# A change to a kernel

A Trainium2 kernel in raw Bass. Each change is traced through the code before it is run; then its result is given, and at the end why.

## The inputs

From the reference program:

~~~python
D_MODEL = 1024
BATCH = 1
SEQ = 512
DEPTH = 1
HEAD_DIM = 64
GRID_W = 64
NA_HEADS = 8
NA_WIN_ROWS = 8
NA_WIN_COLS = 16
NA_QCOL_BLOCK = 16
NA_KCOL_BLOCK = NA_QCOL_BLOCK + NA_WIN_COLS
DIL_CONFIGS = ((128, 1), (512, 4), (2048, 16))
DIL_HEADS_PER_GROUP = 4
DIL_N_GROUPS = len(DIL_CONFIGS)
DIL_QBLOCK = 64
ROT_DIM = HEAD_DIM // 4
ROPE_THETA = 500000.0
NA_WIDTH = NA_HEADS * HEAD_DIM
DIL_WIDTH = DIL_N_GROUPS * DIL_HEADS_PER_GROUP * HEAD_DIM
DIL_OUT_WIDTH = DIL_HEADS_PER_GROUP * HEAD_DIM
IN_WIDTH = 3 * NA_WIDTH + 3 * DIL_WIDTH + 2 * D_MODEL
PEER_HEADS = 8
PEER_NKEYS = 128
PEER_NEXPERTS = PEER_NKEYS * PEER_NKEYS
PEER_QDIM = 256
PEER_TOPK = 16
PEER_CHUNK = 256
PLE_DIM = 256
RMS_EPS = 1e-6
DEPTH_2 = 2
CHUNK = 64
N_EVEN = (DEPTH_2 + 1) // 2
N_ODD = DEPTH_2 // 2
DIFF_HEADS = 4
DIFF_HEAD_DIM = 64
DIFF_V_DIM = 2 * DIFF_HEAD_DIM
DIFF_WIDTH = DIFF_HEADS * DIFF_V_DIM
Q_BLOCK = 128
POOL_WINDOWS = (2, 4, 8, 16)
POOL_GROUPS = len(POOL_WINDOWS)
def setup_inputs(seed=0):
    out = dict(first_inputs(seed))
    for name, value in second_inputs(seed + 1).items():
        if name != "x":
            out[name + "_2"] = value
    return out
def setup_inputs(seed=0):
    import zlib
    import numpy as np
    out = dict(_drawn_inputs(seed))
    spreads = {}
    factors = {'qk_norm_dil': 2.931,
     'norm_ple': 3.419,
     'norm_final_2': 8.08,
     'ab_lambda_2': 3.387,
     'ab_subln_2': 5.201,
     'gla_b_gk_2': 3.288,
     'gla_norm_2': 27.522,
     'norm_ffn_2': 3.887}
    for name, (base, spread) in spreads.items():
        noise = np.random.default_rng([zlib.crc32(name.encode()), seed]).standard_normal(out[name].shape)
        drawn = base * np.exp(spread * noise) if base else spread * noise
        out[name] = jnp.asarray(drawn.astype(out[name].dtype))
    for name, factor in factors.items():
        out[name] = (out[name] * factor).astype(out[name].dtype)
    return out
~~~

## The kernel

This version passes the check below. Parts that the changes do not touch are left out, as marked.

~~~python
from contextlib import ExitStack
import concourse.bass as bass
from concourse import mybir
import numpy as np
F32 = mybir.dt.float32
F32R = mybir.dt.float32r
U32 = mybir.dt.uint32
I32 = mybir.dt.int32
ACT = mybir.ActivationFunctionType
ALU = mybir.AluOpType
AX = mybir.AxisListType
P = 128
T = 512
D = 1024
DC = D // P
# ... lines 16 to 18 left out
RING = 4
# ... lines 20 to 27 left out
DIL0, DIFF0 = 16, 32
PH, NK, TOPK = 8, 128, 16
GB = 64
LAM_INIT = 0.8 - 0.6 * 1.0
CH = P
# ... lines 33 to 43 left out
T_QUERY = 62
T_U = 78
T_V = T_U + 128
T_PLE = T_V + 128
T_AB = T_PLE + 10
T_ABO = T_AB + 16
T_F0 = T_ABO + 8
T_GLA = T_F0 + 64
T_GLO = T_GLA + 24
T_F1 = T_GLO + 8
# ... lines 54 to 64 left out
H_CAT = 40
H_LO = 64
H_NORM = [0, 16, 24, 32, 48, 56, 72, 80]
H_PLAIN = H_NORM[4]
X_MIX = 8
X_PEER = X_MIX + 16 * DC
X_PLE = X_PEER + DC
X_AB = X_PLE + DC
X_F0 = X_AB + 4 * DC
X_GLA = X_F0 + DC
# ... lines 75 to 80 stand in the diff
C_POOL = 69
C_BGK = 73
C_GLAN = 77
C_EPS = 85
C_LAM = 96
C_END = 352
M_ID, M_D, M_256, M_128, M_64, M_ROT = range(6)
WHOLE = [T_GATE + 3 * o + 2 for o in range(DC)] + [T_PLE, T_PLE + 5]
def rounded(n):
    return n + 1 - sum(w <= n for w in WHOLE)
def ffn_tiles():
    order = [("u", j) for j in range(8)]
    for g in range(3):
# ... lines 94 to 101 stand in the diff
        qc = j * NB_COLS + np.arange(P) % NB_COLS
        kc = NA_START[j] + np.arange(NB_WIN)
        first = np.clip(qc - 8, 0, GW - 16)
        see[:, kind] = ((kc[None] >= first[:, None]) & (kc[None] < first[:, None] + 16))[:, None, :]
    return see.reshape(P, 3, GR * NB_WIN)
def constants():
    f = np.float32
    mats = np.zeros((P, 6, P), f)
    mats[:, M_ID] = np.eye(P)
    mats[:, M_D] = 1.0 / D
    mats[:, M_256] = 1.0 / 256
    mats[:, M_128] = 1.0 / P
# ... lines 114 to 153 left out
def program(nc, a, out, gates):
    with ExitStack() as ctx:
        sems = {}
        def S(name):
            if name not in sems:
                sems[name] = ctx.enter_context(nc.semaphore(name))
            return sems[name]
# ... lines 161 to 166 left out
        xT = sb("xT", [P, DC, T])
        hS = sb("hS", [P, 2, DC, T], F32R)
        ring_at = nc.sbuf_base
        ring = sb("ring", [P, RING, DC, P])
        rhigh = sb("rhigh", [P, RING, DC, P], F32R)
        mats = sb("mats", [P, 6, P])
        small = sb("small", [P, C_END])
# ... lines 174 to 180 stand in the diff
        pb = ctx.enter_context(nc.psum_tensor("pb", [P, 8, 512], F32))
        rlow = over(ring_at, 0, [P, RING, DC, P], F32R)
        def mat(n):
            return mats[:, n, :]
        def col(c):
            return small[:, c:c + 1]
        class Area:
            def __init__(self, at=0):
                self.at = at
            def take(self, *dims, dt=F32):
                size = int(np.prod(dims))
                if dt is F32R:
                    v = over(arena_at, self.at, [P, *dims], dt)
                    self.at += size
                    return v[tuple(slice(None) for _ in range(len(dims) + 1))]
                v = arena[:, self.at:self.at + size]
                self.at += size
                assert self.at <= ARENA, self.at
                if dt is not F32:
                    v = v.bitcast(dt)
                if len(dims) == 1:
                    return v
                names = "abcd"[:len(dims)]
                left = " ".join(names)
                return v.rearrange(f"p ({left}) -> p {left}", **dict(zip(names[1:], dims[1:])))
# ... lines 206 to 225 left out
        A.at = at_work
# ... lines 227 to 263 left out
        C.at = at_ch
# ... lines 265 to 271 left out
        F = Area()
        dq = F.take(4, T)
        dk = F.take(4, T)
        dv = F.take(4, T)
        du = F.take(4, T)
        dot = F.take(4, T)
        poolc = F.take(4, T)
        poolw = F.take(4, P)
        diffm = F.take(T)
        dsc = F.take(3, 2, T)
        dpt = F.take(2, T)
# ... lines 283 to 288 stand in the diff
        lq = G.take(GH, T)
        lk = G.take(GH, T)
        lv = G.take(TT, D)
        at_sg = G.at
# ... lines 293 to 295 left out
        at_lev = G.at
# ... lines 297 to 316 left out
        def _(sp):
            sp.dma_start(xT[:, :, :], a["xT"]).then_inc(S("x_in"), 16)
            sp.dma_start(mats[:, :, :], a["c_mats"]).then_inc(S("consts"), 16)
            sp.dma_start(small[:, :], a["small"]).then_inc(S("consts"), 16)
            def tile(n, src):
                if n >= RING:
                    sp.wait_ge(S("tile_done"), n - RING + 1)
# ... lines 324 to 385 left out
                sp.wait_ge(S("tile_done"), g * 16 + (n - RING + 1))
# ... lines 387 to 419 left out
            def ffn(layer, t0):
                src0 = (W_F0, W_F1)[layer]
                for i, (kind, j) in enumerate(ffn_tiles()):
                    tile(t0 + i, a["w"][src0 + j] if kind == "u" else down(layer, j // 8, j % 8))
# ... lines 424 to 437 left out
        def _(gp):
            def split(s, n, g=0, step=0):
                gp.wait_ge(S("w_high"), g * step + rounded(n))
                gp.tensor_tensor(rlow[:, s, :, :], ring[:, s, :, :], rhigh[:, s, :, :].bitcast(F32),
                                 ALU.subtract).then_inc(S("w_split"), 1)
# ... lines 443 to 467 left out
            for gi in range(4):
                gp.wait_ge(S("d_copied"), 16 + gi + 1)
                src = du[:, gi, :]
                for lvl in range(gi + 1):
# ... lines 472 to 474 left out
                    gp.tensor_tensor(d2[:, w:T], src[:, w:T], src[:, 0:T - w], ALU.add).then_inc(S("pool_a"), 1)
# ... lines 476 to 478 left out
                gp.tensor_tensor(src, src, poolc[:, gi, :], ALU.mult).then_inc(S("pool_b"), 1)
                gp.wait_ge(S("pool_b"), gi + 1)
                gp.tensor_tensor(du[:, gi, :], src, du[:, gi, :], ALU.subtract).then_inc(S("pooled"), 1)
# ... lines 482 to 486 left out
            for n in range(DC):
                gp.tensor_scalar(lg[:, n, :], lg[:, n, :], col(C_GLAN + n), None, ALU.mult).then_inc(S("lg_scaled"), 1)
            gp.wait_ge(S("lg_scaled"), 8)
            for c in range(NCH):
                gp.wait_ge(S("lo_copied"), c + 1)
                v = loT[:, :, c * CH:(c + 1) * CH]
                gp.tensor_tensor(v, v, lg[:, :, c * CH:(c + 1) * CH], ALU.mult).then_inc(S("lo_gated"), 1)
            splits(T_GLO + RING, T_END)
        @block.tensor
        def _(pe):
            mm = pe.matmul
            def three(dst, a_high, a_low, b_high, b_low, start, stop):
                mm(dst, a_high, b_high, start=start, stop=False)
                mm(dst, a_high, b_low, start=False, stop=False)
                return mm(dst, a_low, b_high, start=False, stop=stop)
            def slot(n):
                pe.wait_ge(S("w_split"), n + 1)
                return n % RING
# ... lines 505 to 526 stand in the diff
                slot(n + 1)
                s0 = n % RING
                dst = dst.rearrange("p (s o) -> p s o", o=P)
                for c in range(DC):
                    m = three(dst, h[0][:, c, tokens], h[1][:, c, tokens], rhigh[:, s0:s0 + 2, c, :],
                              rlow[:, s0:s0 + 2, c, :], c == 0, c == DC - 1)
                return m
# ... lines 534 to 540 stand in the diff
                        pe.wait_ge(S("qk_normed"), max(i - 3, 1))
                    linear(T_QKNA + i, QK_BANK[i % 4], hwait=0 if i == 0 else None)
                if 1 <= i <= 20:
# ... lines 544 to 546 left out
                    mm(pb[:, 2 + (i - 1) % 2, :], mat(M_64), sq[:, (i - 1) % 2, :], start=True, stop=True)\
# ... lines 548 to 555 left out
            for k, tile0 in enumerate((T_VD12, T_VD12 + 2, T_VA, T_VA + 2, T_VD0)):
# ... lines 557 to 569 left out
                pe.sem_inc(S("tile_done"), 2)
            def attention(n, s0, scores, turn, outp, beside=None):
                scores(0).then_inc(S("at_scores"), 1)
                for i in range(n + 2):
                    if i + 1 < n:
                        if i >= 1:
                            pe.wait_ge(S("at_max"), s0 + i)
                        scores(i + 1).then_inc(S("at_scores"), 1)
                    if 1 <= i <= n:
                        pe.wait_ge(S("at_prob"), s0 + i)
# ... lines 580 to 657 left out
                m.then_inc(S("tile_done"), 1)
# ... lines 659 to 664 left out
            for i in range(PH + 1):
                if i < PH:
                    for half in range(2):
                        if i >= 2:
                            pe.wait_ge(S("q_copied"), 2 * (i - 2) + half + 1)
                        linear(T_QUERY + 2 * i + half, (0, 6)[i % 2] + half,
                               hwait=H_NORM[1] if i == 0 and half == 0 else None)
# ... lines 672 to 691 left out
                m.then_inc(S("tile_done"), 1)
# ... lines 693 to 701 left out
                m.then_inc(S("tile_done"), 1)
# ... lines 703 to 733 left out
            for half in range(2):
# ... lines 735 to 742 left out
                m.then_inc(S("tile_done"), 1)
                for o in range(4):
                    if half == 1:
                        pe.wait_ge(S("e_sig"), o + 1)
                    linear(T_PLE + 5 * half + 1 + o, 4 + o, hwait=H_NORM[2] if half == 0 and o == 0 else None)
            norm(3)
            for i in range(8):
                if i >= 4:
                    pe.wait_ge(S("d_copied"), i - 3)
                linear(T_AB + i, i % 4, hwait=H_NORM[3] if i == 0 else None)
            for n in range(2 * TT):
                if n >= 4:
                    pe.wait_ge(S("d_copied"), 8 + n - 3)
                by_token(pb[:, 4 + n % 4, 0:2 * P], T_AB + 8 + 2 * (n // TT), tokens_of(n % TT))\
                    .then_inc(S("dv_done"), 1)
                if n % TT == TT - 1:
                    pe.wait_ge(S("dv_done"), n + 1)
                    pe.sem_inc(S("tile_done"), 2)
            pe.wait_ge(S("d_copied"), 16)
            def pool_in(i):
                j, r = divmod(i, 4)
                n = T_AB + 12 + j
                if r == 0:
                    slot(n)
                    if j >= 1:
                        pe.wait_ge(S("d_copied"), 16 + j)
# ... lines 769 to 771 left out
                if r == 3:
                    m.then_inc(S("tile_done"), 1)
# ... lines 774 to 779 left out
            def diff_turn(s):
                i, h = divmod(s, 4)
                if s >= 2:
                    pe.wait_ge(S("at_pt"), DIFF0 + s - 1)
                for b in range(i + 1):
                    m = pe.transpose(pb[:, 4 + s % 2, b * P:(b + 1) * P], dsc[:, s % 3, 0, b * P:(b + 1) * P],
                                     mat(M_ID))
                return m
            def diff_out(s):
                i, h = divmod(s, 4)
# ... lines 790 to 820 stand in the diff
                        down(t0 + i, 128 + 32 * layer + j // 8 * 8, x0 + j, j // 8 % 2)
            ffn(4, 0, T_F0, X_AB)
            norm(5)
            for i in range(8):
                if i >= 4:
                    pe.wait_ge(S("l_copied"), i - 3)
                linear(T_GLA + i, i % 4, hwait=H_NORM[5] if i == 0 else None)
            pe.wait_ge(S("gkw_split"), 2)
            for c in range(DC):
                m = three(pb[0:16, 4, :], gkwh[:, c, :], gkwl[:, c, :], hS[:, 0, c, :], hS[:, 1, c, :],
                          c == 0, c == DC - 1)
            m.then_inc(S("gk_low"), 1)
            for n in range(4 * TT):
# ... lines 834 to 843 left out
                if n % TT == TT - 1:
                    pe.wait_ge(S("lv_done"), n + 1)
                    pe.sem_inc(S("tile_done"), 2)
# ... lines 847 to 853 left out
            for n in range(NL + 1):
# ... lines 855 to 863 left out
                for t in range(TT):
                    for h in range(GH):
                        at = slice(h * T + t * P, h * T + (t + 1) * P)
# ... lines 867 to 874 left out
            def local(c):
                if c >= 2:
                    pe.wait_ge(S("lo_copied"), c - 1)
                for h in range(GH):
                    for v in range(2):
                        at = (h % 2 * 2 + v) * CH
# ... lines 881 to 892 left out
            for c in range(NCH):
# ... lines 894 to 905 left out
                for h in range(GH):
                    for v in range(2):
                        at = (h % 2 * 2 + v) * CH
# ... lines 909 to 913 left out
            def glo_half(o, half):
                w = slot(T_GLO + o)
                at = slice(half * 2 * CH, (half + 1) * 2 * CH)
                for c in range(DC):
                    if half == 0:
                        pe.wait_ge(S("h_done"), H_LO + 2)
                    elif c % 2 == 0:
                        pe.wait_ge(S("h_done"), H_LO + 5 + c // 2)
                    m = three(pb[:, o, at], rhigh[:, w, c, :], rlow[:, w, c, :], hS[:, 0, c, at], hS[:, 1, c, at],
                              c == 0, c == DC - 1)
                if half == 1:
                    m.then_inc(S("tile_done"), 1)
# ... lines 926 to 928 left out
            for o in range(DC):
                if o < 4:
                    glo_half(o, 1)
# ... lines 932 to 944 stand in the diff
                for m in range(made[0], n + 1):
                    if m not in WHOLE:
                        part(m % RING, 16 * (m // RING + 1))
                made[0] = max(made[0], n + 1)
# ... lines 949 to 976 stand in the diff
                    sc.wait_ge(S("tile_done"), T_QKNA + i + 1)
                    if i >= 2:
                        sc.wait_ge(S("qk_ms"), i - 1)
                    sc.activation(sq[:, i % 2, :], pb[:, QK_BANK[i % 4], :], ACT.Square).then_inc(S("qk_sq"), 1)
                if i >= 1:
# ... lines 982 to 988 left out
                    sc.activation(std[:, j % 2, :], pb[:, 2 + j % 2, :], ACT.Sqrt,
                                  bias=col(C_EPS + 1) if query else eps,
                                  scale=64.0 if query else 1.0).then_inc(S("qk_std"), 1)
                if 2 <= i < 18:
                    e, c = divmod(i - 2, DC)
                    if i == 2:
                        sc.wait_ge(S("h_done"), 8)
# ... lines 996 to 1007 left out
            def attention(n, s0, exp, pt, beside=None):
                for i in range(n + 1):
                    if i < n:
                        sc.wait_ge(S("at_neg"), s0 + i + 1)
                        exp(i).then_inc(S("at_exp"), 1)
                    if i >= 1:
                        sc.wait_ge(S("at_turned"), s0 + i)
                        if i >= 3:
                            sc.wait_ge(S("at_pv"), s0 + i - 2)
# ... lines 1017 to 1019 left out
            def na_exp(s):
                for e in range(2):
                    v = sc1n[:, s % 3, e * 256:(e + 1) * 256]
                    m = sc.activation(v, v, ACT.Exp, bias=st1[:, s % 2, 2 + e:3 + e],
                                      accum_out=st1[:, s % 2, 4 + e:5 + e])
# ... lines 1025 to 1034 left out
            for o in range(DC + 1):
                if o < DC:
                    for e in range(2):
                        parts(T_GATE + 3 * o + e + 3)
                        sc.wait_ge(S("tile_done"), T_GATE + 3 * o + e + 1)
                        if o >= 2:
                            sc.wait_ge(S("gated"), o - 1)
                        sc.activation(sig[:, o % 2, e, :], pb[:, (o % 2) * 4 + e, :], ACT.Sigmoid)\
                            .then_inc(S("sig_done"), 1)
                if o >= 1:
# ... lines 1045 to 1053 stand in the diff
                        parts(T_QUERY + 2 * i + half + 3)
                        sc.wait_ge(S("tile_done"), T_QUERY + 2 * i + half + 1)
                        if i >= 2:
                            sc.wait_ge(S("s_done"), i - 1)
# ... lines 1058 to 1066 left out
            def gelu(k):
                parts(T_U + k + 3)
                sc.wait_ge(S("tile_done"), T_U + k + 1)
# ... lines 1070 to 1072 left out
            def act_high(e, half, k, g=0, step=0):
                sc.wait_ge(S("e_raw"), g * step + (e + 1))
                sc.activation(actS[:, half, 0, k, :], std[:, k % 2, :], ACT.Copy).then_inc(S("e_high"), 1)
# ... lines 1076 to 1087 left out
            for q in range(T // 4):
# ... lines 1089 to 1092 left out
                t0 = 4 * q % GB
                src = pb[:, 4 + q % 4, :].rearrange("p (t i) -> p i t", i=P)
                sc.activation(gbuf[:, b % 2, :, t0:t0 + 4], src, ACT.Copy).then_inc(S("gb_copied"), 1)
# ... lines 1096 to 1103 left out
            with sc.Fori(0, 7) as g:
                for r in range(16):
                    if r % 8 == 0:
                        sc.wait_ge(S("tile_done"), g * 16 + (T_V + r))
# ... lines 1108 to 1110 left out
            made[0] = T_V + 115
            for r in range(112, NK):
                if r < 120:
                    if r == 112:
# ... lines 1115 to 1136 stand in the diff
                    sc.wait_ge(S("e_act"), e - 1)
                    sc.activation(std[:, j % 2, :], ga[:, j % 2, :], ACT.Square).then_inc(S("e_raw"), 1)
                    if k >= 1:
# ... lines 1140 to 1159 stand in the diff
                dst = dq[:, i, :] if i < 4 else dk[:, i - 4, :]
                sc.activation(dst, pb[:, i % 4, :], ACT.Copy, scale=0.125 if i < 4 else 1.0)\
                    .then_inc(S("d_copied"), 1)
            for n in range(2 * TT):
                if n % TT == 0:
                    parts(T_AB + 8 + 2 * (n // TT) + 3)
                sc.wait_ge(S("dv_done"), n + 1)
                h = n // TT * 2 * P
                sc.activation(dv[:, n % TT, h:h + 2 * P], pb[:, 4 + n % 4, 0:2 * P], ACT.Copy)\
                    .then_inc(S("d_copied"), 1)
            parts(T_AB + 15)
            sc.wait_ge(S("lam_dot"), 1)
            sc.activation(lam[:, 2:4], lam[:, 0:2], ACT.Exp).then_inc(S("lam_exp"), 1)
            def pool_in(i):
                if i >= 6 and i % 4 == 2:
                    parts(T_ABO + i // 4 - 1)
                if i >= 4 and i % 4 == 0:
# ... lines 1177 to 1182 stand in the diff
                    v = dsc[:, s % 3, e, 0:w]
                    m = sc.activation(v, v, ACT.Exp, bias=st2[:, s % 2, 2 + e:3 + e],
                                      accum_out=st2[:, s % 2, 4 + e:5 + e])
                return m
            attention(16, DIFF0, diff_exp,
# ... lines 1188 to 1211 stand in the diff
                dst2 = lq[:, i, :] if i < 4 else lk[:, i - 4, :]
                sc.activation(dst2, pb[:, i % 4, :], ACT.Copy, scale=float(P ** -0.5) if i < 4 else 1.0)\
                    .then_inc(S("l_copied"), 1)
# ... lines 1215 to 1225 left out
            for h in range(GH):
                sc.activation(lz[:, h, :], pb[:, h, :], ACT.Abs, bias=col(C_BGK + h)).then_inc(S("lz_a"), 1)
            sc.wait_ge(S("lz_a"), 4)
            lzf = lz.rearrange("p h t -> p (h t)")
            sc.activation(lzf, lzf, ACT.Exp, scale=-1.0).then_inc(S("lz_a"), 1)
            sc.wait_ge(S("lz_a"), 5)
            sc.activation(lzf, lzf, ACT.Ln, bias=col(C_EPS + 3)).then_inc(S("lz_c"), 1)
# ... lines 1233 to 1250 left out
            for n in range(NL + 1):
                if n + 1 < NL:
                    level_exp(n + 1)
                sc.wait_ge(S("tile_done"), T_GLA + 16 + n + 1)
# ... lines 1255 to 1263 left out
            def high_piece(i):
                c, n0, n1 = pieces[i]
                at = slice(c * CH, (c + 1) * CH)
                high(H_LO + i, hS[:, 0, n0:n1, at], loT[:, n0:n1, at])
            for c in range(NCH):
# ... lines 1269 to 1272 left out
                sc.activation(lsq, src, ACT.Square).then_inc(S("lo_sq"), 1)
# ... lines 1274 to 1276 left out
                    sc.wait_ge(S("lo_scaled"), c - 1)
                sc.activation(rstd[:, c % 2, :], pb[:, 4 + c % 2, :], ACT.Sqrt, bias=eps).then_inc(S("lo_std"), 1)
                if c >= 1 and c < 3:
# ... lines 1280 to 1287 stand in the diff
                ve.wait_ge(S("std_done"), k + 1)
                ve.reciprocal(rstd[:, 0, :], std[:, 0, :]).then_inc(S("rstd_done"), 1)
                ve.wait_ge(S("rstd_done"), k + 1)
                if k == 7:
                    for c in range(DC):
                        ve.scalar_tensor_tensor(xT[:, c, :], xT[:, c, :], col(C_GAIN + 8 * k + c), rstd[:, 0, :],
                                                ALU.mult, ALU.mult).then_inc(S("final_done"), 1)
                    return
                split(H_NORM[k],
# ... lines 1297 to 1307 stand in the diff
                        if c >= 2:
                            ve.wait_ge(S("h_done"), h0 + c - 1)
                        write(c, tmp[:, c % 2, :]).then_inc(S("h_raw"), 1)
                    if c >= 1:
                        ve.wait_ge(S("h_high"), h0 + c)
                        ve.tensor_tensor(dst[:, 1, chunk(c - 1), :], tmp[:, (c - 1) % 2, :],
                                         dst[:, 0, chunk(c - 1), :].bitcast(F32), ALU.subtract).then_inc(S("h_done"), 1)
            norm(0)
            ve.wait_ge(S("rope_in"), 16)
            for i in range(22):
                if i < 20:
                    ve.wait_ge(S("qk_std"), i + 1)
                    if i == 0:
                        ve.wait_ge(S("h_done"), 8)
                    ve.reciprocal(rstd[:, i % 2, :], std[:, i % 2, :]).then_inc(S("qk_rstd"), 1)
# ... lines 1323 to 1385 left out
            def na_prob(s):
                ve.reciprocal(st1[:, s % 2, 6:8], st1[:, s % 2, 4:6]).then_inc(S("at_rsum"), 1)
# ... lines 1388 to 1407 left out
            def dil_prob(s):
                ve.reciprocal(st1[:, s % 2, 6:7], st1[:, s % 2, 4:5]).then_inc(S("at_rsum"), 1)
# ... lines 1410 to 1417 left out
            ve.wait_ge(S("at_out"), DIL0 + 16)
            def merge(o, to):
                b0 = (o % 2) * 4
                ve.wait_ge(S("tile_done"), T_GATE + 3 * o + 3)
                ve.wait_ge(S("sig_done"), 2 * o + 2)
                ve.tensor_tensor(mt[:, o % 2, :, :], pb[:, b0 + 2:b0 + 4, :], sig[:, o % 2, :, :], ALU.mult)\
                    .then_inc(S("gated"), 1)
                ve.wait_ge(S("gated"), o + 1)
                return ve.tensor_tensor(to, mt[:, o % 2, 0, :], mt[:, o % 2, 1, :], ALU.add)
            split(H_MIX, merge, sq, lambda c: c, mS)
            def add_x(c, bank):
# ... lines 1429 to 1436 stand in the diff
            norm(1)
            for i in range(PH):
                s1 = ssb[:, i, :, :]
# ... lines 1440 to 1442 left out
                for f in range(8):
                    m = ve.max(top[:, f, 0:8], s1[:, f, :])
                m.then_inc(S("tk_max"), 1)
                ve.wait_ge(S("tk_max"), 4 * i + 1)
                for f in range(8):
                    ve.max_index(tix[:, f, 0:8], top[:, f, 0:8], s1[:, f, :])
# ... lines 1449 to 1525 left out
            for t in range(T):
# ... lines 1527 to 1532 left out
                ve.tensor_scalar(oh1[:, t % 8, :], iota, chT[:, 0, t:t + 1], chT[:, 2, t:t + 1],
                                 ALU.is_equal, ALU.mult).then_inc(S("oh_done"), 1)
            def act_low(e, half, k, g=0, step=0):
                ve.wait_ge(S("e_high"), g * step + (e + 1))
                ve.tensor_tensor(actS[:, half, 1, k, :], std[:, k % 2, :], actS[:, half, 0, k, :].bitcast(F32),
                                 ALU.subtract).then_inc(S("e_act"), 1)
# ... lines 1539 to 1545 left out
            def add_down(n, x, g=0, step=0):
                ve.wait_ge(S("tile_done"), g * step + (n + 1))
                ve.wait_ge(S("x_upd"), g * step + (x - 7))
# ... lines 1549 to 1555 left out
            with ve.Fori(0, 7) as g:
                for r in range(16):
                    gated(9 + r, g)
                    act_low(8 + r, (r // 8 + 1) % 2, r % 8, g, 16)
                    add_down(T_V + r, X_MIX + r, g, 16)
            for r in range(112, NK):
                if r + 9 < NK:
# ... lines 1563 to 1576 stand in the diff
                ve.wait_ge(S("e_mul"), o + 1)
                ve.tensor_tensor(xT[:, o, :], xT[:, o, :], et[:, o % 2, :], ALU.add).then_inc(S("x_upd"), 1)
            ve.wait_ge(S("x_upd"), X_PLE)
            norm(3)
            for e in range(2):
                l0 = C_LAM + 2 * e * HD
                m = ve.tensor_tensor_reduce(lamp[:, e, :], small[:, l0:l0 + HD], small[:, l0 + HD:l0 + 2 * HD],
                                            1.0, 0.0, ALU.mult, ALU.add, lam[:, e:e + 1])
            m.then_inc(S("lam_dot"), 1)
            ve.wait_ge(S("lam_exp"), 1)
            ve.tensor_tensor(lam[:, 4:5], lam[:, 3:4], lam[:, 2:3], ALU.subtract).then_inc(S("lam_a"), 1)
            ve.wait_ge(S("lam_a"), 1)
            ve.tensor_scalar(lam[:, 5:6], lam[:, 4:5], -LAM_INIT, None, ALU.add).then_inc(S("lam_a"), 1)
            ve.wait_ge(S("lam_a"), 2)
            def diff_max(s):
# ... lines 1592 to 1594 left out
                smax_of(DIFF0, s, [(dsc[:, s % 3, e, 0:w], pb[:, (s % 2) * 2 + e, 0:w], diffm[:, T - w:T])
                                    for e in range(2)], st2)
            def diff_prob(s):
                w = (s // 4 + 1) * P
                ve.reciprocal(st2[:, s % 2, 6:8], st2[:, s % 2, 4:6]).then_inc(S("at_rsum"), 1)
                ve.wait_ge(S("at_rsum"), DIFF0 + s + 1)
                v1, v2 = dsc[:, s % 3, 0, 0:w], dsc[:, s % 3, 1, 0:w]
                ve.tensor_scalar(st2[:, s % 2, 5:6], st2[:, s % 2, 7:8], lam[:, 5:6], None, ALU.mult)
# ... lines 1603 to 1633 stand in the diff
                        low_plain(k, o - 1)
                low_plain(k, DC - 1)
                ve.wait_ge(S("std_done"), k + 1)
                ve.reciprocal(rstd[:, 0, :], std[:, 0, :]).then_inc(S("rstd_done"), 1)
                ve.wait_ge(S("rstd_done"), k + 1)
# ... lines 1639 to 1646 stand in the diff
                    ve.wait_ge(S("e_raw"), e - 1)
                    ve.scalar_tensor_tensor(ga[:, j % 2, :], pb[:, j % 4, :], 0.0, rstd[:, 0, :],
                                            ALU.max, ALU.mult).then_inc(S("e_read"), 1)
                    if j % 8 >= 1:
                        act_low(e - 1, j // 8 % 2, j % 8 - 1)
                    if j % 8 == 7:
                        act_low(e, j // 8 % 2, 7)
            ffn(4, 0, T_F0, X_AB, 4)
            ve.wait_ge(S("x_upd"), X_F0)
            norm(5)
# ... lines 1657 to 1659 left out
            ve.tensor_tensor(gkwl, gkw, gkwh.bitcast(F32), ALU.subtract).then_inc(S("gkw_split"), 1)
# ... lines 1661 to 1669 left out
            ve.tensor_tensor(laf, laf, lz.rearrange("p h t -> p (h t)"), ALU.subtract).then_inc(S("decay_step"), 1)
            ve.wait_ge(S("decay_step"), 1)
            ve.tensor_scalar(laf, laf, 1.0 / 16, None, ALU.mult).then_inc(S("decay_step"), 1)
# ... lines 1673 to 1743 left out
            def low_piece(i):
                c, n0, n1 = pieces[i]
                at = slice(c * CH, (c + 1) * CH)
# ... lines 1747 to 1773 left out
def kernel(x, p, norm_mix, w_in, qk_norm_na, na_rel_bias, qk_norm_dil, w_branch_na, w_branch_dil, w_out,
# ... lines 1775 to 1813 left out
    at = np.arange(P)
# ... lines 1815 to 1844 left out
~~~

## The check

Each version is built for the chip and then run in the instruction-level simulator with its race detector on. The run must end, and the outputs must be finite and agree with the reference within bounds. A version can fail by a data race, a semaphore race, a deadlock, NaN or inf, wrong values, a read of memory that it has not written, or a refusal by the build. The simulator fills memory that was never written with NaN and refuses most reads of bytes that still belong to an earlier tile.

## Change 1, to the kernel above

~~~diff
--- before.py
+++ after.py
@@ -75,6 +75,7 @@
 X_F1 = X_GLA + 4 * DC
 QK_BANK = [0, 1, 6, 7]
 MS_BANK = [7, 7, 3, 7, 3, 3, 7, 3]
+POOL_BANK = [7, 5, 3, 6]
 C_GAIN = 0
 C_QK = 64
 C_SUBLN = 68
@@ -94,8 +95,6 @@
         order += [("u", 8 * (g + 1) + k) for k in range(8)]
         order += [("v", 8 * g + c) for c in range(8)]
     return order + [("v", 24 + c) for c in range(8)]
-def cat_chunk(n):
-    return n // 2 + 4 * (n % 2)
 def window():
     see = np.zeros((P, 3, GR, NB_WIN), bool)
     for kind, j in ((0, 0), (1, 1), (2, 3)):
@@ -174,7 +173,6 @@
         sq = sb("sq", [P, 2, T])
         std = sb("std", [P, 2, T])
         rstd = sb("rstd", [P, 2, T])
-        sq_sum = rstd[:, 1, :]
         ARENA = 28100
         arena_at = nc.sbuf_base
         arena = sb("arena", [P, ARENA])
@@ -283,6 +281,7 @@
         st2 = F.take(2, 8)
         ptmp = F.take(2, T)
         lam = F.take(8)
+        st3 = F.take(16)
         lamp = F.take(2, HD)
         assert F.at <= (ARENA - 2 * DC * T) // 8 * 8
         G = Area()
@@ -505,22 +504,17 @@
             def norm(k):
                 if k == 3:
                     pe.wait_ge(S("x_upd"), X_PLE)
-                pe.wait_ge(S("sq_added"), 6 * k)
-                mm(pb[:, MS_BANK[k], :], mat(M_D), sq_sum, start=True, stop=False)
-                pe.wait_ge(S("sq_done"), 8 * k + 8)
-                mm(pb[:, MS_BANK[k], :], mat(M_D), sq[:, 1, :], start=False, stop=True).then_inc(S("sq_used"), 1)
-            def norm_first():
                 for c in range(DC):
-                    pe.wait_ge(S("sq_done"), c + 1)
-                    mm(pb[:, MS_BANK[0], :], mat(M_D), sq[:, c % 2, :], start=c == 0, stop=c == DC - 1)\
+                    pe.wait_ge(S("sq_done"), 8 * k + c + 1)
+                    mm(pb[:, MS_BANK[k], :], mat(M_D), sq[:, c % 2, :], start=c == 0, stop=c == DC - 1)\
                         .then_inc(S("sq_used"), 1)
-            def linear(n, bank, h=hS, hwait=None, chunks=range(DC)):
+            def linear(n, bank, h=hS, hwait=None):
                 w = slot(n)
-                for i, c in enumerate(chunks):
+                for c in range(DC):
                     if hwait is not None:
-                        pe.wait_ge(S("h_done"), hwait + i + 1)
+                        pe.wait_ge(S("h_done"), hwait + c + 1)
                     m = three(pb[:, bank, :], rhigh[:, w, c, :], rlow[:, w, c, :], h[:, 0, c, :], h[:, 1, c, :],
-                              i == 0, i == DC - 1)
+                              c == 0, c == DC - 1)
                 m.then_inc(S("tile_done"), 1)
             def by_token(dst, n, tokens, h=(hS[:, 0, :, :], hS[:, 1, :, :])):
                 slot(n)
@@ -534,7 +528,7 @@
             def tokens_of(t):
                 return slice(t * P, (t + 1) * P)
             pe.wait_ge(S("consts"), 32)
-            norm_first()
+            norm(0)
             for i in range(22):
                 if i < 20:
                     if i >= 3:
@@ -790,31 +784,59 @@
                 if s >= 1:
                     pe.wait_ge(S("at_out"), DIFF0 + s)
                 for b in range(i + 1):
-                    m = mm(pb[:, 6, 0:P], dv[:, b, h * P:(h + 1) * P], dpt[:, s % 2, b * P:(b + 1) * P],
+                    m = mm(pb[:, 6, 0:P], dpt[:, s % 2, b * P:(b + 1) * P], dv[:, b, h * P:(h + 1) * P],
                            start=b == 0, stop=b == i)
                 return m
             attention(16, DIFF0, diff_scores, diff_turn, diff_out, pool_in)
-            for h in range(4):
-                if h >= 2:
-                    pe.wait_ge(S("do_std"), h - 1)
-                    pe.wait_ge(S("h_raw"), H_CAT + 2 * h - 2)
-                pe.wait_ge(S("do_sq"), h + 1)
-                mm(pb[:, h % 2, :], mat(M_128), sq[:, h % 2, :], start=True, stop=True).then_inc(S("do_ms"), 1)
+            def project(h):
                 pe.wait_ge(S("pooled"), h + 1)
-                mm(pb[:, 2 + h % 2, :], poolw[:, h, :], du[:, h, :], start=True, stop=True)\
-                    .then_inc(S("pool_mm"), 1)
+                mm(pb[:, POOL_BANK[h], :], poolw[:, h, :], du[:, h, :], start=True, stop=True).then_inc(S("pool_mm"), 1)
+            def turn_block(i):
+                pe.wait_ge(S("do_scaled"), i + 1)
+                for h in range(4):
+                    m = pe.transpose(pb[:, i, h * P:(h + 1) * P], dot[:, i, h * P:(h + 1) * P], mat(M_ID))
+                m.then_inc(S("do_turned"), 1)
+            def abo_half(o, chunks):
+                w = slot(T_ABO + o)
+                for c in chunks:
+                    if o == 0 and c >= 4:
+                        pe.wait_ge(S("h_done"), H_CAT + c - 3)
+                    m = three(pb[:, 4 + o, :], rhigh[:, w, c, :], rlow[:, w, c, :], hS[:, 0, c, :], hS[:, 1, c, :],
+                              c == 4, c == 3)
+                return m
+            pe.wait_ge(S("d_copied"), 20)
+            pe.wait_ge(S("at_max"), DIFF0 + 16)
+            for h in range(3):
+                project(h)
+            for i in range(3):
+                turn_block(i)
+            pe.wait_ge(S("at_out"), DIFF0 + 16)
+            project(3)
+            for o in range(4):
+                abo_half(o, range(4, 8))
+                if o == 1:
+                    turn_block(3)
+            pe.wait_ge(S("h_done"), H_CAT + 8)
+            def mean_square(k, c):
+                pe.wait_ge(S("sq_done"), 8 * k + c + 1)
+                mm(pb[:, MS_BANK[k], :], mat(M_D), sq[:, c % 2, :], start=c == 0, stop=c == DC - 1)\
+                    .then_inc(S("sq_used"), 1)
             for o in range(DC):
-                if o >= 4:
+                if o < 4:
+                    abo_half(o, range(4)).then_inc(S("tile_done"), 1)
+                else:
                     pe.wait_ge(S("x_upd"), X_PLE + o - 3)
-                linear(T_ABO + o, 4 + o % 4, hwait=H_CAT if o == 0 else None,
-                       chunks=[cat_chunk(n) for n in range(DC)])
+                    linear(T_ABO + o, o)
+                if o >= 2:
+                    mean_square(4, o - 2)
             def ffn(k, layer, t0, x0):
+                mean_square(k, 6)
                 for i, (kind, j) in enumerate(ffn_tiles()):
                     if i == 3:
                         pe.wait_ge(S("std_done"), k + 1)
                     if i == 0:
                         linear(t0, 0, h=hF, hwait=H_NORM[k])
-                        norm(k)
+                        mean_square(k, 7)
                     elif kind == "u":
                         up(t0 + i, 128 + 32 * layer + j, h=hF)
                     else:
@@ -932,13 +954,15 @@
                 else:
                     pe.wait_ge(S("x_upd"), X_F0 + o - 3)
                     linear(T_GLO + o, o % 4)
+                if o >= 2:
+                    mean_square(6, o - 2)
             ffn(6, 1, T_F1, X_GLA)
             norm(7)
         @block.scalar
         def _(sc):
             eps = col(C_EPS)
             def high(n, dst, src):
-                sc.wait_ge(S("h_raw"), n + 1 - (8 if n > H_PLAIN else 0))
+                sc.wait_ge(S("h_raw"), n + 1 - DC * ((n > H_CAT) + (n > H_PLAIN)))
                 sc.activation(dst, src, ACT.Copy).then_inc(S("h_high"), 1)
             made = [0]
             def parts(n):
@@ -949,28 +973,25 @@
             def part(s, count):
                 sc.wait_ge(S(f"w{s}"), count)
                 sc.activation(rhigh[:, s, :, :], ring[:, s, :, :], ACT.Copy).then_inc(S("w_high"), 1)
-            def square(k, c, x_before):
-                sc.wait_ge(S("x_upd"), x_before - 7 + c)
-                if c >= 3:
-                    sc.wait_ge(S("sq_added"), 6 * (k - 1) + c - 2)
-                sc.activation(sq_sum if c == 0 else sq[:, c % 2, :], xT[:, c, :], ACT.Square)\
-                    .then_inc(S("sq_done"), 1)
-            def mean_root(k):
-                sc.wait_ge(S("sq_used"), 8 + k)
+            def norm(k, x_before):
+                for c in range(DC):
+                    g = 8 * k + c
+                    if k == 0:
+                        if c == 0:
+                            sc.wait_ge(S("x_in"), 16)
+                            sc.wait_ge(S("consts"), 32)
+                    else:
+                        sc.wait_ge(S("x_upd"), x_before - 7 + c)
+                    if g >= 2:
+                        sc.wait_ge(S("sq_used"), g - 1)
+                    sc.activation(sq[:, c % 2, :], xT[:, c, :], ACT.Square).then_inc(S("sq_done"), 1)
+                sc.wait_ge(S("sq_used"), 8 * k + 8)
                 sc.activation(std[:, 0, :], pb[:, MS_BANK[k], :], ACT.Sqrt, bias=eps).then_inc(S("std_done"), 1)
-            def highs(k):
-                for c in range(DC):
-                    high(H_NORM[k] + c, hS[:, 0, c, :], sq[:, c % 2, :])
-            sc.wait_ge(S("x_in"), 16)
-            sc.wait_ge(S("consts"), 32)
-            for c in range(DC):
-                if c >= 2:
-                    sc.wait_ge(S("sq_used"), c - 1)
-                sc.activation(sq[:, c % 2, :], xT[:, c, :], ACT.Square).then_inc(S("sq_done"), 1)
-            sc.wait_ge(S("sq_used"), 8)
-            sc.activation(std[:, 0, :], pb[:, MS_BANK[0], :], ACT.Sqrt, bias=eps).then_inc(S("std_done"), 1)
-            parts(2)
-            highs(0)
+                if k < 7:
+                    parts([0, T_QUERY, T_PLE, T_AB, T_F0, T_GLA, T_F1][k] + 2)
+                    for c in range(DC):
+                        high(H_NORM[k] + c, hS[:, 0, c, :], sq[:, c % 2, :])
+            norm(0, 0)
             for i in range(21):
                 if i < 20:
                     parts(T_QKNA + i + 3)
@@ -1045,9 +1066,7 @@
                     high(H_MIX + o - 1, mS[:, 0, o - 1, :], sq[:, (o - 1) % 2, :])
             for o in range(DC):
                 parts(T_OUT + o + 3)
-                square(1, o, X_MIX)
-            mean_root(1)
-            highs(1)
+            norm(1, X_MIX)
             for i in range(PH + 1):
                 if i < PH:
                     for half in range(2):
@@ -1115,22 +1134,20 @@
                         sc.wait_ge(S("tile_done"), T_V + r)
                     act_high(8 + r, 1, r % 8)
                 parts(T_V + r + 3)
-                if r >= 120:
-                    square(2, r - 120, X_PEER)
             def norm_plain(k, x0, t0):
                 for c in range(DC):
                     parts(t0 - 5 + c)
                     sc.wait_ge(S("x_upd"), x0 - 7 + c)
                     sc.activation(hF[:, 0, c, :], xT[:, c, :], ACT.Identity, scale=col(C_GAIN + 8 * k + c))\
                         .then_inc(S("h_high"), 1)
-                    square(k, c, x0)
-                mean_root(k)
-            def hidden(t0, e0, k_next, x_next):
+                    sc.wait_ge(S("sq_used"), 8 * k + c - 1)
+                    sc.activation(sq[:, c % 2, :], xT[:, c, :], ACT.Square).then_inc(S("sq_done"), 1)
+                sc.wait_ge(S("sq_used"), 8 * k + 8)
+                sc.activation(std[:, 0, :], pb[:, MS_BANK[k], :], ACT.Sqrt, bias=eps).then_inc(S("std_done"), 1)
+            def hidden(t0, e0):
                 for i, (kind, j) in enumerate(ffn_tiles()):
                     parts(min(t0 + i + 3, T_END - 1))
                     if kind == "v":
-                        if j >= 24:
-                            square(k_next, j - 24, x_next)
                         continue
                     e, k = e0 + j, j % 8
                     sc.wait_ge(S("e_read"), e + 1)
@@ -1140,20 +1157,14 @@
                         act_high(e - 1, j // 8 % 2, k - 1)
                     if k == 7:
                         act_high(e, j // 8 % 2, k)
-            mean_root(2)
-            highs(2)
+            norm(2, X_PEER)
             for o in range(DC):
                 parts(T_PLE + 4 + o + (o >= 4))
                 sc.wait_ge(S("tile_done"), T_PLE + 2 + o + (o >= 4))
                 if o >= 2:
                     sc.wait_ge(S("x_upd"), X_PEER + o - 1)
                 sc.activation(esig[:, o % 2, :], pb[:, 4 + o % 4, :], ACT.Sigmoid).then_inc(S("e_sig"), 1)
-                if o >= 1:
-                    square(3, o - 1, X_PLE)
-            square(3, 7, X_PLE)
-            mean_root(3)
-            parts(T_AB + 2)
-            highs(3)
+            norm(3, X_PLE)
             for i in range(8):
                 parts(T_AB + i + 3)
                 sc.wait_ge(S("tile_done"), T_AB + i + 1)
@@ -1177,6 +1188,21 @@
                     j = i // 4 - 1
                     sc.wait_ge(S("tile_done"), T_AB + 12 + j + 1)
                     sc.activation(du[:, j, :], pb[:, 7, :], ACT.Copy).then_inc(S("d_copied"), 1)
+                if i == 15:
+                    root(0, 12)
+                if i >= 4:
+                    diff_square(i - 4)
+            def diff_square(s):
+                sc.wait_ge(S("at_out"), DIFF0 + s + 1)
+                if s >= 8:
+                    sc.wait_ge(S("do_sq"), s - 7)
+                sc.activation(sq[:, s // 4 % 2, s % 4 * P:(s % 4 + 1) * P],
+                              dot[:, s // 4, s % 4 * P:(s % 4 + 1) * P], ACT.Square,
+                              accum_out=st3[:, s:s + 1]).then_inc(S("do_sq"), 1)
+            def root(s0, s1):
+                sc.wait_ge(S("do_sq"), s1)
+                sc.activation(st3[:, s0:s1], st3[:, s0:s1], ACT.Sqrt, bias=col(C_EPS + 2),
+                              scale=1.0 / (P * (1.0 - LAM_INIT) ** 2)).then_inc(S("do_std"), 1)
             def diff_exp(s):
                 w = (s // 4 + 1) * P
                 for e in range(2):
@@ -1188,24 +1214,25 @@
                       lambda s: sc.activation(dpt[:, s % 2, 0:(s // 4 + 1) * P],
                                               pb[:, 4 + s % 2, 0:(s // 4 + 1) * P], ACT.Copy), pool_in)
             parts(T_ABO + 3)
-            sc.wait_ge(S("at_out"), DIFF0 + 16)
-            for h in range(4):
-                if h >= 2:
-                    sc.wait_ge(S("do_ms"), h - 1)
-                sc.activation(sq[:, h % 2, :], dot[:, h, :], ACT.Square).then_inc(S("do_sq"), 1)
-                sc.wait_ge(S("do_ms"), h + 1)
-                if h >= 2:
-                    sc.wait_ge(S("do_rstd"), h - 1)
-                sc.activation(std[:, h % 2, :], pb[:, h % 2, :], ACT.Sqrt, bias=col(C_EPS + 2),
-                              scale=1.0 / (1.0 - LAM_INIT) ** 2).then_inc(S("do_std"), 1)
-                for n in ((), (0, 1), (2, 3), (4, 5, 6, 7))[h]:
-                    high(H_CAT + n, hS[:, 0, cat_chunk(n), :], dsc[:, 0, n % 2, :])
-            def ffn(k, layer, t0, x0, x_next):
+            def high_pool(h):
+                sc.wait_ge(S("pool_mm"), h + 1)
+                sc.activation(hS[:, 0, 4 + h, :], pb[:, POOL_BANK[h], :], ACT.Identity, scale=col(C_POOL + h))\
+                    .then_inc(S("h_high"), 1)
+            for h in range(3):
+                high_pool(h)
+            for s in range(13, 16):
+                diff_square(s)
+            root(12, 16)
+            high_pool(3)
+            for i in range(4):
+                sc.wait_ge(S("do_turned"), i + 1)
+                sc.activation(hS[:, 0, 0:4, i * P:(i + 1) * P], pb[:, i, :].rearrange("p (h t) -> p h t", t=P),
+                              ACT.Identity, scale=col(C_SUBLN)).then_inc(S("h_high"), 1)
+            def ffn(k, layer, t0, x0):
                 norm_plain(k, x0, t0)
-                hidden(t0, 128 + 32 * layer, k + 1, x_next)
-            ffn(4, 0, T_F0, X_AB, X_F0)
-            mean_root(5)
-            highs(5)
+                hidden(t0, 128 + 32 * layer)
+            ffn(4, 0, T_F0, X_AB)
+            norm(5, X_F0)
             for i in range(8):
                 parts(T_GLA + i + 3)
                 sc.wait_ge(S("tile_done"), T_GLA + i + 1)
@@ -1280,8 +1307,8 @@
                     high_piece(c - 1)
             for i in range(2, 8):
                 high_piece(i)
-            ffn(6, 1, T_F1, X_GLA, X_F1)
-            mean_root(7)
+            ffn(6, 1, T_F1, X_GLA)
+            norm(7, X_F1)
         @block.vector
         def _(ve):
             def norm(k):
@@ -1297,11 +1324,6 @@
                       lambda c, to: ve.scalar_tensor_tensor(to, xT[:, c, :], col(C_GAIN + 8 * k + c),
                                                             rstd[:, 0, :], ALU.mult, ALU.mult),
                       sq, lambda c: c, hS)
-            def sum_square(k, c):
-                ve.wait_ge(S("sq_done"), 8 * k + c + 1)
-                if c >= 2:
-                    ve.wait_ge(S("sq_added"), 6 * (k - 1) + c - 1)
-                ve.tensor_tensor(sq_sum, sq_sum, sq[:, c % 2, :], ALU.add).then_inc(S("sq_added"), 1)
             def split(h0, write, tmp, chunk, dst):
                 for c in range(DC + 1):
                     if c < DC:
@@ -1429,8 +1451,6 @@
                 return ve.tensor_tensor(xT[:, c, :], pb[:, bank, :], xT[:, c, :], ALU.add)\
                     .then_inc(S("x_upd"), 1)
             for o in range(DC):
-                if o >= 2:
-                    sum_square(1, o - 1)
                 ve.wait_ge(S("tile_done"), T_OUT + o + 1)
                 add_x(o, o % 4)
             ve.wait_ge(S("x_upd"), X_MIX)
@@ -1563,14 +1583,10 @@
                     gated(9 + r)
                 if r + 8 < NK:
                     act_low(8 + r, 1, r % 8)
-                if r >= 122:
-                    sum_square(2, r - 121)
                 add_down(T_V + r, X_MIX + r)
             ve.wait_ge(S("x_upd"), X_PEER)
             norm(2)
             for o in range(DC):
-                if o >= 2:
-                    sum_square(3, o - 1)
                 ve.wait_ge(S("e_sig"), o + 1)
                 ve.tensor_tensor(et[:, o % 2, :], pb[:, o % 4, :], esig[:, o % 2, :], ALU.mult)\
                     .then_inc(S("e_mul"), 1)
@@ -1603,31 +1619,41 @@
                 ve.tensor_scalar(v1, v1, st2[:, s % 2, 6:7], None, ALU.mult).then_inc(S("diff_both"), 1)
                 ve.wait_ge(S("diff_both"), s + 1)
                 return ve.scalar_tensor_tensor(v1, v2, st2[:, s % 2, 5:6], v1, ALU.mult, ALU.add)
+            def diff_scale(i0, i1):
+                r = st3[:, 4 * i0:4 * i1]
+                ve.reciprocal(r, r).then_inc(S("do_rstd"), 1)
+                ve.wait_ge(S("do_rstd"), 2 if i0 else 1)
+                for i in range(i0, i1):
+                    v = dot[:, i, :].rearrange("p (h v) -> p h v", v=P)
+                    ve.tensor_tensor(v, v, st3[:, 4 * i:4 * i + 4].unsqueeze(2).to_broadcast([P, 4, P]), ALU.mult)\
+                        .then_inc(S("do_scaled"), 1)
             def diff_outp(s):
                 i, h = divmod(s, 4)
-                return ve.tensor_copy(dot[:, h, i * P:(i + 1) * P], pb[:, 6, 0:P])
+                if s == 14:
+                    ve.wait_ge(S("do_std"), 1)
+                    diff_scale(0, 3)
+                return ve.tensor_copy(dot[:, i, h * P:(h + 1) * P], pb[:, 6, 0:P])
             attention(16, DIFF0, 3, diff_max, diff_prob, diff_outp)
-            def cat(n, to):
-                h = n // 2
-                if n % 2 == 0:
-                    ve.wait_ge(S("do_std"), h + 1)
-                    ve.reciprocal(rstd[:, h % 2, :], std[:, h % 2, :]).then_inc(S("do_rstd"), 1)
-                    ve.wait_ge(S("do_rstd"), h + 1)
-                    if h == 0:
-                        ve.wait_ge(S("at_out"), DIFF0 + 16)
-                    return ve.scalar_tensor_tensor(to, dot[:, h, :], col(C_SUBLN), rstd[:, h % 2, :],
-                                                   ALU.mult, ALU.mult)
-                ve.wait_ge(S("pool_mm"), h + 1)
-                return ve.tensor_scalar(to, pb[:, 2 + h % 2, :], col(C_POOL + h), None, ALU.mult)
-            split(H_CAT, cat, dsc[:, 0, :, :], cat_chunk, hS)
+            def low_pool(h):
+                ve.wait_ge(S("h_high"), H_CAT + h + 1)
+                ve.scalar_tensor_tensor(hS[:, 1, 4 + h, :], pb[:, POOL_BANK[h], :], col(C_POOL + h),
+                                        hS[:, 0, 4 + h, :].bitcast(F32), ALU.mult, ALU.subtract).then_inc(S("h_done"), 1)
+            for h in range(3):
+                low_pool(h)
+            ve.wait_ge(S("do_std"), 2)
+            diff_scale(3, 4)
+            low_pool(3)
+            for i in range(4):
+                at = slice(i * P, (i + 1) * P)
+                ve.wait_ge(S("h_high"), H_CAT + 4 + i + 1)
+                ve.scalar_tensor_tensor(hS[:, 1, 0:4, at], pb[:, i, :].rearrange("p (h t) -> p h t", t=P), col(C_SUBLN),
+                                        hS[:, 0, 0:4, at].bitcast(F32), ALU.mult, ALU.subtract).then_inc(S("h_done"), 1)
             def low_plain(k, c):
                 ve.wait_ge(S("h_high"), H_NORM[k] + c + 1)
                 ve.scalar_tensor_tensor(hF[:, 1, c, :], xT[:, c, :], col(C_GAIN + 8 * k + c),
                                         hF[:, 0, c, :].bitcast(F32), ALU.mult, ALU.subtract).then_inc(S("h_done"), 1)
             def ffn(k, layer, t0, x0, bank0):
                 for o in range(DC):
-                    if o >= 2:
-                        sum_square(k, o - 1)
                     ve.wait_ge(S("tile_done"), t0 - DC + o + 1)
                     add_x(o, bank0 + o % 4)
                     if o >= 1:
@@ -1639,8 +1665,6 @@
                 for i, (kind, j) in enumerate(ffn_tiles()):
                     e = 128 + 32 * layer + j
                     if kind == "v":
-                        if j >= 26:
-                            sum_square(k + 1, j - 25)
                         add_down(t0 + i, x0 + j)
                         continue
                     ve.wait_ge(S("tile_done"), t0 + i + 1)
~~~

### Trace

1. The hunks in order.
 - Constants: `POOL_BANK = [7, 5, 3, 6]` added, `cat_chunk` and `sq_sum` dropped, `st3 = F.take(16)` added before `lamp`.
 - PE `norm(k)`: eight matmuls of `mat(M_D)` against `sq[:, c % 2]` into `MS_BANK[k]`, semaphores `sq_done` and `sq_used`. `norm_first` is gone, and `linear` loses `chunks`.
 - PE `diff_out`: operands swapped, bank 6.
 - PE tail after attention: `project`, `turn_block`, `abo_half`, `mean_square`, on banks 0-7.
 - PE `ffn` and the GLO loop: `mean_square` at lag 2.
 - ACT: `high` offset, `norm(k, x_before)`, `norm_plain`, `hidden`.
 - ACT `pool_in`: gains `root(0, 12)` and `diff_square(i - 4)`. Semaphores `do_sq`, `do_std`, `at_out`; buffers `sq`, `dot`, `st3`.
 - ACT tail: `high_pool`, three squares, `root(12, 16)`, turned highs.
 - DVE: `sum_square` removed. `diff_scale` is placed inside `diff_outp` at s == 14. `low_pool` and turned lows added.

2. Names. Are `sq_added`, `sq_sum`, `cat_chunk`, `square`, `mean_root` or `highs` still used? Every printed use is on a removed line, including `sq_added` in PE `norm`, ACT `square` and DVE `sum_square`. Closed for the printed lines.

3. Mean-square counts. `sq_done` and `sq_used` now both advance by eight per norm. For k = 0, c = 0 and 1 need no wait, and c = 2 waits `sq_used >= 1`. For k = 1, c = 0 the square has g = 8 and waits `sq_used >= 7`, which is the matmul that read `sq[:, 0]` at g = 6. The last, g = 15, waits 14. The root waits `8 * k + 8`. In `norm_plain`, `8 * k + c - 1` equals g - 1. The producers and consumers match.

4. The `high` offset. Raw writes now exist for n = 0..39 only below `H_CAT`, because the CAT group makes no `h_raw`. For norm 5, n = 56, the wait is 57 - 8 * 2 = 41. The count before it is 40, and the first write of norm 5 makes 41. For n = 64 (`H_LO`) the wait is 49, after 40 + 8. Closed by `DC * ((n > H_CAT) + (n > H_PLAIN))`.

5. `diff_out`. The product of `dpt` (keys by queries, stationary) and `dv` (keys by values, moving) gives queries by values. `diff_outp` stores it in `dot[:, i, h * P:(h + 1) * P]`, so the row is a token of block i and the columns are head h. The square with `accum_out=st3[:, s:s + 1]` then sums over the 128 values of one token and head. s = 4i + h matches `st3[:, 4 * i:4 * i + 4]` in `diff_scale`. The scale `1.0 / (P * ...)` replaces the mean by `M_128`. The arithmetic is consistent.

6. ACT `pool_in`, where `root` and the squares sit on one queue. The printed body ends:
 `if i == 15: root(0, 12)`
 `if i >= 4: diff_square(i - 4)`
 `root(s0, s1)` begins with `sc.wait_ge(S("do_sq"), s1)`, here 12. The only increment of `do_sq` is in `diff_square`, one each. Does `do_sq` reach 12 before that wait?
 - Trip i = 4: `diff_square(0)`, which brings `do_sq` to 1.
 - Trip i = 9: `diff_square(5)`, which brings it to 6.
 - Trip i = 12: `diff_square(8)` first waits `do_sq >= 1`, then brings it to 9.
 - Trip i = 14: `diff_square(10)`, which brings it to 11.
 - Trip i = 15: `root(0, 12)` comes first and waits `do_sq >= 12` with the value at 11. The twelfth increment is `diff_square(11)`, issued by the next statement of the same trip on the same engine.
 The Trainium skill says each engine has its own instruction stream and that ScalarE's queue is strict FIFO. The square behind the blocked wait cannot pass it.

7. Could the call of `beside` in ACT `attention` alter this count? Its line is left out. The loop is `for i in range(n + 1)`, i = 0..16. The copy of `du[:, j, :]` at `j = i // 4 - 1` must reach j = 3 for `d_copied` to reach 20, so i = 16 is called. The code after the loop squares `range(13, 16)`, so s = 0..12 belong to i = 4..16, once each. At i = 15 only s = 0..10 are behind the engine. Calling i twice would repeat a `du` copy and its increment. The count of 11 holds.

8. Does another engine add to `do_sq`? The old increment in the ACT loop over h is removed. DVE and PE print only `do_scaled`, `do_rstd`, `do_turned` and waits. No other printed line increments it, so the wait is never met.

9. What follows from the stall. `do_std` stays at 0. DVE reaches `diff_outp(14)` and waits `S("do_std"), 1`, so `at_out` stops at DIFF0 + 14. PE in turn waits for `at_out` at DIFF0 + 16 before `project(3)`, and for `do_scaled` in `turn_block(0)`. No path feeds ACT. The cycle is already complete on ACT alone, so DVE's position does not matter.

10. Does anything earlier go wrong? The squares at i = 4..14 write `sq[:, s // 4 % 2, ...]`. The previous users of `sq` are norm 3's high and low parts. Each square waits `at_out >= DIFF0 + s + 1`, which DVE increments after its norm 3 splits in program order. For s >= 8 the same columns as s - 8 are overwritten, ordered by `do_sq >= s - 7`. `dot` at block i is written by DVE before the `at_out` count that ACT waits on. The new read of `st3` by `root` would lie behind the blocked wait. No fault is found before the stall.

11. The tail, briefly. Project banks 7, 5 and 3 follow `d_copied >= 20` and `at_max >= DIFF0 + 16`; bank 6 follows `at_out >= DIFF0 + 16`. Mean squares in bank 3 start after `h_done >= H_CAT + 8`, when transposed block 3 has been read. `linear(T_ABO + o, o)` for o = 4..7 uses the banks that `add_x(o, bank0 + o % 4)` reads with bank0 = 4. None of this is reached.

12. Weighing. One fault is certain on every schedule: ACT waits for a twelfth `do_sq` whose increment is issued after the wait on ACT's own queue. Nothing printed before it races or yields bad values. The forecast is a deadlock during the differential attention, at ACT trip i = 15.

Verdict before the run: it deadlocks (chance of passing: 3 in 100).

### Result

The version deadlocked.

~~~text
DeadlockException: Deadlock detected!
simulate(): machine quiescent with 28 timeline(s) still parked — deadlock:
  core 0 I-10930: parked on SemWait { wait: SyncWait { sync_type: semaphore, id: 165, ant_name: Some("at_pt"), wait_mode: sem_ge_imm, wait_value: Some(48), wait_reg: None }, receive_overhead_ns: 12 }
  core 0 I-1295: parked on SemWait { wait: SyncWait { sync_type: semaphore, id: 108, ant_name: Some("tile_done"), wait_mode: sem_ge_imm, wait_value: Some(361), wait_reg: None }, receive_overhead_ns: 0 }
  core 0 I-18188: parked on SemWait { wait: SyncWait { sync_type: semaphore, id: 218, ant_name: Some("do_sq"), wait_mode: sem_ge_imm, wait_value: Some(12), wait_reg: None }, receive_overhead_ns: 8 }
  core 0 I-1869: parked on SemWait { wait: SyncWait { sync_type: semaphore, id: 142, ant_name: Some("d_copied"), wait_mode: sem_ge_imm, wait_value: Some(20), wait_reg: None }, receive_overhead_ns: 35 }
[cut]
~~~

## Trying a fix

Step 6 found it: the message's `do_sq` wait for 12 is `root(0, 12)` at trip 15, holding back `diff_square(11)`, its twelfth increment. The message is cut after four waits. The repair must issue that square before the root; swapping the two calls does so.

~~~diff
--- before.py
+++ after.py
@@ -1189,8 +1189,8 @@
                     sc.wait_ge(S("tile_done"), T_AB + 12 + j + 1)
                     sc.activation(du[:, j, :], pb[:, 7, :], ACT.Copy).then_inc(S("d_copied"), 1)
+                if i >= 4:
+                    diff_square(i - 4)
                 if i == 15:
                     root(0, 12)
-                if i >= 4:
-                    diff_square(i - 4)
             def diff_square(s):
                 sc.wait_ge(S("at_out"), DIFF0 + s + 1)
~~~

Trip 15 now squares s = 11, whose `at_out` wait of DIFF0 + 12 needs only `diff_outp(11)`, before DVE stops at s = 14. `do_sq` reaches 12, so the root can release `diff_scale(0, 3)`. Trip 16 squares s = 12 and the tail the last three, as counted. The new risk is the tail, never reached so far: its reused banks and left-out lines may hide another fault. The printed waits there agree, so a pass is likelier. Chance of passing: 82 in 100.

The patched version passed the check.

The run confirms that the swapped order ends the deadlock and that the outputs, with the tail now run, agree with the reference within the bounds, though the patched version was not run on a chip. The patch cures the fault: the root still waits for all twelve squares, and no part of the change is given up. It puts one more square, with its `at_out` wait, ahead of the root. The tail's `root(12, 16)` already follows its squares, so no second place needs mending.

## Why change 1 failed

The deciding rule is the code's order plus the Trainium skill (the architecture and PSUM pages): each engine has its own instruction stream, and ScalarE's queue is strict FIFO. By that rule a chip would hang too (not run). Before the change, ACT only raised `do_sq`; the printed wait on it, `h + 1`, stood on PE, so no `do_sq` wait on ACT could hold back the square it counted.

The trace in hindsight. The forecast was right, and step 6 decided it.

Step 9 misplaces PE: "PE in turn waits for `at_out` at DIFF0 + 16 before `project(3)`". The parked `at_pt` wait at 48 is likely PE's, still inside attention. The tail's own first wait, `d_copied` at 20, also stands before `project(3)`, as do `turn_block(0)` to `turn_block(2)`.

Step 7 inferred the calls of `beside`, whose line is left out, from the loop bounds and the code after the loop. The parked `d_copied` at 20 supports it: the fourth `du` copy, due on trip 16, had not been made. Steps 10 and 11 judged code that the failing run did not contradict; the patched version passed in the simulator.

To carry over. When a wait for a total is added to a loop that also produces the increments on the same in-order engine, count the increments issued before that wait, those of earlier trips included, and not those that the same trip issues after it.
